# A change to a kernel

A Trainium2 kernel in Tile for eight cores. Each change is traced through the code before it is run; then its result is given, and at the end why.

## The inputs

From the reference program:

~~~python
D_MODEL = 1024
BATCH = 1
SEQ = 1024
DEPTH = 1
GRID_W = 64
CTX_LEN = 256
MIX_W = D_MODEL
F_GROUPS = 4
F_DIM = D_MODEL // 8
FOURIER_W = F_GROUPS * F_DIM
GDN_HEADS = 4
GDN_DK = D_MODEL // 8
GDN_DV = D_MODEL // 8
QK_W = GDN_HEADS * GDN_DK
V_W = GDN_HEADS * GDN_DV
IN_W = FOURIER_W + 2 * QK_W + 2 * V_W + 4 * GDN_HEADS
SHORT_CONV = 3
CHUNK = 64
D_FF = ((8 * D_MODEL // 3 + 127) // 128) * 128
EPS = 1e-6
kernel_name = "hybrid_fourier_gdn_convglu_dit"
_drawn_inputs = setup_float32
def setup_float32(seed: int = 0) -> dict:
    key = jax.random.key(0)
    ks = jax.random.split(key, 20)
    f32 = jnp.float32
    def nrm(k, shape, s):
        return jax.random.normal(k, shape, f32) * s
    L = DEPTH
    x = nrm(ks[0], (BATCH, SEQ, D_MODEL), 1.0)
    c = nrm(ks[1], (BATCH, D_MODEL), 1.0)
    ctx = nrm(ks[2], (BATCH, CTX_LEN, D_MODEL), 1.0)
    c_ctx = nrm(ks[3], (D_MODEL,), 1.0)
    w_ada = nrm(ks[4], (L, D_MODEL, 6 * D_MODEL), 0.5 * D_MODEL ** -0.5)
    b_ada = nrm(ks[5], (L, 6 * D_MODEL), 0.02)
    g_pre_mix = 1.0 + nrm(ks[6], (L, D_MODEL), 0.1)
    g_post_mix = 1.0 + nrm(ks[7], (L, D_MODEL), 0.1)
    g_pre_ffn = 1.0 + nrm(ks[8], (L, D_MODEL), 0.1)
    g_post_ffn = 1.0 + nrm(ks[9], (L, D_MODEL), 0.1)
    w_in = nrm(ks[10], (L, D_MODEL, IN_W), D_MODEL ** -0.5)
    w_qkv_conv = nrm(ks[11], (L, SHORT_CONV, 2 * QK_W + V_W), SHORT_CONV ** -0.5)
    a_log = jnp.log(jax.random.uniform(ks[12], (L, 2, GDN_HEADS), f32, minval=1.0, maxval=16.0))
    dt = jnp.exp(jax.random.uniform(ks[13], (L, 2, GDN_HEADS), f32,
                                    minval=math.log(1e-3), maxval=math.log(1e-1)))
    dt_bias = dt + jnp.log(-jnp.expm1(-dt))
    g_gdn = 1.0 + nrm(ks[14], (L, GDN_DV), 0.1)
    w_fourier = nrm(ks[15], (L, F_GROUPS, F_DIM, F_DIM), F_DIM ** -0.5)
    w_out = nrm(ks[16], (L, MIX_W, D_MODEL), MIX_W ** -0.5)
    w_up = nrm(ks[17], (L, D_MODEL, 2 * D_FF), D_MODEL ** -0.5)
    w_dwc = nrm(ks[18], (L, 3, 3, D_FF), 1.0 / 3.0)
    w_down = nrm(ks[19], (L, D_FF, D_MODEL), D_FF ** -0.5)
    return {"x": x, "c": c, "ctx": ctx, "c_ctx": c_ctx, "w_ada": w_ada, "b_ada": b_ada,
            "g_pre_mix": g_pre_mix, "g_post_mix": g_post_mix, "g_pre_ffn": g_pre_ffn,
            "g_post_ffn": g_post_ffn, "w_in": w_in, "w_qkv_conv": w_qkv_conv, "a_log": a_log,
            "dt_bias": dt_bias, "g_gdn": g_gdn, "w_fourier": w_fourier, "w_out": w_out,
            "w_up": w_up, "w_dwc": w_dwc, "w_down": w_down}
def setup_float32(seed=0):
    import zlib
    import numpy as np
    out = dict(_drawn_inputs(seed))
    spreads = {}
    factors = {'ctx': 19.384, 'c_ctx': 21.404, 'g_gdn': 2.798}
    for name, (base, spread) in spreads.items():
        noise = np.random.default_rng([zlib.crc32(name.encode()), seed]).standard_normal(out[name].shape)
        drawn = base * np.exp(spread * noise) if base else spread * noise
        out[name] = __import__('jax').numpy.asarray(drawn.astype(out[name].dtype))
    for name, factor in factors.items():
        out[name] = (out[name] * factor).astype(out[name].dtype)
    return out
def setup_inputs():
    return {k: jnp.asarray(v).astype(jnp.bfloat16) for k, v in setup_float32(0).items()}
~~~

## The kernel

This version passes the check below. Parts that the changes do not touch are left out, as marked.

~~~python
import numpy as np
import ml_dtypes
from concourse import mybir
import concourse.bass as bass
BF = mybir.dt.bfloat16
F32 = mybir.dt.float32
ACT = mybir.ActivationFunctionType
ALU = mybir.AluOpType
G = [list(range(8))]
NC = 10
CT = (128, 128, 96)
LEVELS = (2, 4, 8, 16, 32, 64)
def input_shard_spec():
    return {
        "a_log": (None, "hbm", ("core_a", "core_b")),
        "dt_bias": (None, "hbm", ("core_a", "core_b")),
        "w_dwc": (None, None, None, ("core_a", "core_b", "hbm")),
    }
def _bf(a):
    return np.ascontiguousarray(a.astype(np.float32).astype(ml_dtypes.bfloat16))
def _constants():
    i = np.arange(128)
    ident = np.eye(128)
# ... lines 24 to 38 left out
    lv = []
# ... lines 40 to 50 left out
def kernel(tc, ins, outs):
# ... lines 52 to 63 left out
    mm = nc.tensor.matmul
    V, S, P = nc.vector, nc.scalar, nc.gpsimd
    ld = nc.sync.dma_start
    def T(pool, shape, dt=BF, name=None, tag="", bufs=None, offset=None):
        kw = {} if offset is None else {"offset": offset}
        return pool.tile(shape, dt, name=name, tag=tag or name, bufs=bufs, **kw)
    with tc.sbuf_pool(name="cp", bufs=1) as cp, tc.sbuf_pool(name="xp", bufs=1) as xp, \
            tc.sbuf_pool(name="hp", bufs=1) as hp, tc.sbuf_pool(name="wp", bufs=1) as wp, \
            tc.psum_pool(name="pp", bufs=8) as pp:
        def ps(name="ps"):
            return pp.tile([128, 512], F32, name=name, tag="ps")
# ... lines 75 to 80 left out
        u_my = T(cp, [128, 512], BF, "u_my")
        u_all = T(cp, [128, 8, 512], BF, "u_all")
# ... lines 83 to 89 left out
        perm, ident = permt[:, 0:128], permt[:, 128:256]
# ... lines 91 to 94 left out
        ccos, csin = cbf[:, 128:256], cbf[:, 256:384]
        maskadd = cbf[:, 384:640]
        m1 = cbf[:, 640:768]
        lvm = [cbf[:, 768 + 64 * k:832 + 64 * k] for k in range(6)]
# ... lines 99 to 105 left out
        with tc.collective(replica_groups=G, shared_outs=[t[:] for t in [mod1_all, modc_all, mod2_all, u_all, orecv] + h2_all], sems=12) as cc:
            sems = list(cc.sems)
            def allgather(dst, src):
                sem = sems.pop()
                n = cc.remote_dma_broadcast_einops(dst, src, remote_sem=sem, repeat="R p f -> S p R f")
                cc.wait_inc(sem, n, acquire=[dst])
            def alltoall(dst, src):
                sem = sems.pop()
                n = cc.remote_dma_broadcast_einops(dst, src, remote_sem=sem, rearrange="R p S f -> S p R f")
                cc.wait_inc(sem, n, acquire=[dst])
            c2r = T(cp, [128, 2, 8], BF, "c2r")
            ld(out=c2r[:, 0, :], in_=ins["c"][0].rearrange("(p k) -> p k", p=128))
# ... lines 118 to 126 left out
            def ldx(c):
                src, n, i = (ctx, 2, c) if c < 2 else (x, 8, c - 2)
                ld(out=xt[c][:], in_=src[0][bass.ds((dd * (n - 1 - 2 * i) + i) * 128, 128), :])
# ... lines 130 to 191 left out
            ET = T(wp, [128, NC, 256], BF, "ET", offset=43008)
            chunks = ((0, 256, 1), (256, 512, 259), (768, 512, 771))
            def rstd(dst, src, n, w):
                V.tensor_scalar(dst, src, 1.0 / n, 1e-6, op0=ALU.mult, op1=ALU.add)
                P.tensor_tensor(dst, dst, mhalf.broadcast_to([128, w]), op=ALU.pow)
            def sumsq(src, col, act):
                if act:
                    S.activation(junk[:], src, ACT.Square, accum_out=ss[:, col:col + 1])
                else:
                    V.scalar_tensor_tensor(junk2[:], src, 1.0, src, op0=ALU.mult, op1=ALU.mult, accum_out=ss[:, col:col + 1])
            def rst(c):
                rstd(rs[:, c:c + 2], ss[:, c:c + 2], 1024, 2)
            def diag(c):
                Pd = T(cp, [128, 128], BF, "Pd", bufs=3)
                V.tensor_scalar(Pd[:], perm, rs[:, c:c + 1], None, op0=ALU.mult)
                return Pd
            def turn(c, Pd):
                for k0 in (0, 4):
                    pt = ps("pt")
                    for k in range(4):
                        mm(pt[:, k * 128:(k + 1) * 128], xt[c][:, (k0 + k) * 128:(k0 + k + 1) * 128], Pd[:], start=True, stop=True)
                    dst = hT[:, k0:k0 + 4, c * 128:(c + 1) * 128]
                    srcv = pt[:].rearrange("p (k t) -> p k t", k=4)
                    (V.tensor_copy if k0 == 0 else S.copy)(dst, srcv)
            def scale_weights(s, ks):
                for k in ks:
                    V.tensor_scalar(ws[s][:, k, :], wqkv[:, k, :, :].rearrange("p t n -> p (t n)"), A1[:, k, s:s + 1], None, op0=ALU.mult)
            def project(ci, t):
                t0, n, r0 = chunks[ci]
                s = 1 if ci == 0 else 0
                pr = ps("pr")
                for k in range(8):
                    mm(pr[:, 0:n], ws[s][:, k, t * 128:(t + 1) * 128], hT[:, k, t0:t0 + n], start=k == 0, stop=k == 7)
                return pr
            def keep(ci, t, pr):
                t0, n, r0 = chunks[ci]
                s = 1 if ci == 0 else 0
                if t == 1:
                    V.tensor_scalar(rawp[:, t, r0:r0 + n], pr[:, 0:n], bias[:, 2 * t + s:2 * t + s + 1], None, op0=ALU.add)
                else:
                    S.activation(rawp[:, t, r0:r0 + n], pr[:, 0:n], ACT.Identity, bias=bias[:, 2 * t + s:2 * t + s + 1])
            ET_ = mybir.EngineType
            with tc.manual_schedule(engines={ET_.PE, ET_.Activation, ET_.DVE}):
# ... lines 235 to 304 left out
                sumsq(xt[8][:], 8, True)
                sumsq(xt[9][:], 9, False)
                rst(8)
                d6, d7 = diag(6), diag(7)
# ... lines 309 to 324 left out
                abv = pab[:, 0:20].rearrange("p (c w) -> p w c", w=2)
                V.tensor_tensor(y[:, :, 0:2], abv[:, :, 0:2], bias[:, 8:10].unsqueeze(2).broadcast_to([128, 2, 2]), op=ALU.add)
                V.tensor_tensor(y[:, :, 2:NC], abv[:, :, 2:NC], bias[:, 6:8].unsqueeze(2).broadcast_to([128, 2, 8]), op=ALU.add)
                ya = T(cp, [128, 2, NC], F32, "ya")
                S.activation(ya[:, 1, :], y[:, 1, :], ACT.Abs)
                S.activation(ya[:, 0, :], y[:, 0, :], ACT.Exp, scale=-1.0)
                S.activation(ya[:, 1, :], ya[:, 1, :], ACT.Exp, scale=-1.0)
                S.activation(ya[:, 1, :], ya[:, 1, :], ACT.Ln, bias=1.0)
                beta = T(cp, [128, NC], F32, "beta")
                V.tensor_scalar(beta[:], ya[:, 0, :], 1.0, None, op0=ALU.add)
                V.reciprocal(beta[:], beta[:])
                V.tensor_copy(cwf[:], cw[:])
                for t in range(3):
                    for j in range(3):
                        V.tensor_scalar(cdg[:, 3 * t + j, :], ident, cwf[:, t, j:j + 1], None, op0=ALU.mult)
                p20 = project(2, 1)
                V.scalar_tensor_tensor(ya[:, 1, :], y[:, 1, :], 0.0, ya[:, 1, :], op0=ALU.max, op1=ALU.add)
                gv = T(cp, [128, NC], F32, "gv")
                V.tensor_scalar(gv[:], ya[:, 1, :], nega[:], -1.0, op0=ALU.mult, op1=ALU.mult)
# ... lines 344 to 362 left out
                prb = prw[:].bitcast(BF)
                nc.tensor.transpose(prb[0:30, 0:128], Rs[:].rearrange("p s c -> p (s c)"), ident)
                Rr = T(cp, [30, 128], BF, "Rr")
                V.tensor_copy(Rr[:], prb[0:30, 0:128])
                cj = T(cp, [128, NC], F32, "cj")
                V.tensor_scalar(cj[:], gcc, -1.0, None, op0=ALU.mult)
                ex = T(cp, [128, 3, NC], F32, "ex")
                V.tensor_copy(ex[:, 0, :], gcc)
                V.tensor_tensor(ex[:, 1, :], gl, gcc, op=ALU.subtract)
                V.tensor_copy(ex[:, 2, :], gl)
                keep(2, 2, p22)
                S.activation(ex[:], ex[:], ACT.Exp)
                V.tensor_scalar(ex[:, 0, :], ex[:, 0, :], -1.0, None, op0=ALU.mult)
            sumsq(xo[:], 10, False)
            rstd(rs[:, 10:11], ss[:, 10:11], 1024, 1)
            eqT = T(xp, [128, NC, 128], BF, "eqT", offset=16384)
            def decays(c):
                pe = ps("pe")
                mm(pe[:, 0:384], sel[0:30, c, :], Rr[:].unsqueeze(1).broadcast_to([30, 3, 128]), start=True, stop=False)
                mm(pe[:, 0:256], ident, maskadd, start=False, stop=True)
                S.activation(ET[:, c, :], pe[:, 0:256], ACT.Exp, bias=cj[:, c:c + 1])
                S.activation(eqT[:, c, :], pe[:, 256:384], ACT.Exp)
            sse = T(cp, [128, NC, 2], F32, "sse")
# ... lines 386 to 389 left out
            V.memset(sm[:, 7:8], 0.5)
            expo = sm[:, 6:8]
            sq = T(cp, [128, NC, 2, 128], BF, "sq")
            def silu2(dst, src, tag, view=lambda a: a):
                th = T(cp, [128, 512], F32, "th", tag=tag)
                n = src.shape[-1]
                S.activation(th[:, 0:n], src, ACT.Tanh, scale=0.5)
                V.scalar_tensor_tensor(dst, view(th[:, 0:n]), 1.0, view(src), op0=ALU.add, op1=ALU.mult)
            def conv(ci):
                t0, n, r0 = chunks[ci]
                c0, c1 = t0 // 128, (t0 + n) // 128
                for t in (1, 0, 2):
                    pc = ps("pc")
                    for j in range(3):
                        mm(pc[:, 0:n], cdg[:, 3 * t + j, :], rawp[:, t, r0 - 1 + j:r0 - 1 + j + n], start=j == 0, stop=j == 2)
                    dst = vT[:, c0:c1, :] if t == 2 else kq[:, c0:c1, t, :]
                    silu2(dst, pc[:, 0:n], ("junk", "junk2")[(t + ci) % 2], lambda a: a.rearrange("p (c t) -> p c t", t=128))
                V.tensor_tensor(sq[:, c0:c1], kq[:, c0:c1], kq[:, c0:c1], op=ALU.mult)
            def norms(ci):
                t0, n, r0 = chunks[ci]
                c0, c1 = t0 // 128, (t0 + n) // 128
                pg = ps("pg")
                for c in range(c0, c1):
                    for w in range(2):
                        mm(pg[:, 2 * (c - c0) + w:2 * (c - c0) + w + 1], sq[:, c, w, :], onesb[:, 0:1], start=True, stop=True)
                pgv = pg[:, 0:2 * (c1 - c0)].rearrange("p (c w) -> p c w", w=2)
                V.tensor_scalar(sse[:, c0:c1, 1], pgv[:, :, 1], 0.25, 1e-6, op0=ALU.mult, op1=ALU.add)
                V.tensor_scalar(sse[:, c0:c1, 0], pgv[:, :, 0], 128.0, 512e-6, op0=ALU.mult, op1=ALU.add)
                V.reciprocal(cb[:, c0:c1], sse[:, c0:c1, 1])
                V.scalar_tensor_tensor(cb[:, c0:c1], cb[:, c0:c1], 0.25, beta[:, c0:c1], op0=ALU.mult, op1=ALU.mult)
                V.tensor_tensor(kd[:, c0:c1], ex[:, 1, c0:c1], cb[:, c0:c1], op=ALU.mult)
                P.tensor_tensor(prt[:, c0:c1, :], sse[:, c0:c1, :], expo.unsqueeze(1).broadcast_to([128, c1 - c0, 2]), op=ALU.pow)
            conv(0)
            for c in range(4):
                decays(c)
            conv(1)
            norms(0)
            conv(2)
            norms(1)
            for c in range(4, NC):
                decays(c)
            norms(2)
            Pdo = T(cp, [128, 128], BF, "Pd", bufs=3)
            V.tensor_scalar(Pdo[:], ident, rs[:, 10:11], None, op0=ALU.mult)
            for k0 in (0, 4):
                pt = ps("pt")
                for k in range(4):
                    mm(pt[:, k * 128:(k + 1) * 128], xo[:, (k0 + k) * 128:(k0 + k + 1) * 128], Pdo[:], start=True, stop=True)
                for k in range(4):
                    V.tensor_scalar(hTo[:, k0 + k, :], pt[:, k * 128:(k + 1) * 128], A1[:, k0 + k, 0:1], B1[:, k0 + k, 0:1], op0=ALU.mult, op1=ALU.add)
            pu = ps("pu")
            for k in range(8):
                mm(pu[:], hTo[:, k, :], wu[:, k, :], start=k == 0, stop=k == 7)
            V.tensor_copy(u_my[:], pu[:])
            allgather(u_all[:], u_my[:])
            zs = T(cp, [128, 512], BF, "zs")
            pz = ps("pz")
            for k in range(8):
                mm(pz[:], hTo[:, k, :], wz[:, k, :], start=k == 0, stop=k == 7)
            silu2(zs[:], pz[:], "junk")
            wadac = T(cp, [128, 8, 256], BF, "wadac", tag="wada1")
            ld(out=wadac[:], in_=ins["w_ada"][0][:, bass.ds(pid * 256 + 3072, 256)].rearrange("(p k) n -> p k n", p=128))
            wout = [T(xp, [128, 1024], BF, f"wout{k}", offset=2048 * k) for k in range(8)]
            for k in range(8):
                ld(out=wout[k][:], in_=ins["w_out"][0][k * 128:(k + 1) * 128, :])
            wup = T(cp, [128, 2, 8, 352], BF, "wup")
            for t in (1, 0):
                ld(out=wup[:, t], in_=ins["w_up"][0][:, bass.ds(pid * 352 + 2816 * t, 352)].rearrange("(k p) n -> p k n", p=128))
            GA = T(cp, [128, NC, 3, 128], BF, "GA")
            F = T(cp, [128, NC, 2, 128], BF, "F")
            QD = T(cp, [128, NC, 128], BF, "QD")
            UW = T(cp, [128, NC, 2, 128], BF, "UW", tag="sq")
            Xl = [T(hp, [128, NC, 128], BF, f"X{i}", offset=2560 * i) for i in range(6)]
            MT = T(hp, [128, NC, 128], BF, "MT", offset=15360)
            RT = T(hp, [128, NC, 128], BF, "RT", offset=17920)
            TT = T(cp, [128, NC, 128], BF, "TT", tag="hTo")
            Tm = T(cp, [128, NC, 128], BF, "Tm")
            for i in range(6):
                P.memset(Xl[i][:], 0.0)
            def prep(c):
                pk = ps("pk")
                mm(pk[:, 0:256], kq[:, c, 1, :], kq[:, c, :, :], start=True, stop=True)
                V.scalar_tensor_tensor(GA[:, c, 1:3, :], pk[:, 0:256].rearrange("p (a b) -> p a b", a=2), cb[:, c:c + 1], ET[:, c, :].rearrange("p (a b) -> p a b", a=2), op0=ALU.mult, op1=ALU.mult)
                P.tensor_tensor(QD[:, c, :], kq[:, c, 0, :], eqT[:, c, :], op=ALU.mult)
                pkt = ps("pkt")
                pkb = pkt[:].bitcast(BF)
                nc.tensor.transpose(pkb[:, 0:128], kq[:, c, 1, :], ident)
                nc.tensor.transpose(pkb[:, 128:256], vT[:, c, :], ident)
                S.activation(F[:, c, 0, :], pkb[:, 128:256], ACT.Copy, scale=prt[:, c, 1:2])
                V.tensor_scalar(F[:, c, 1, :], pkb[:, 0:128], ex[:, 0, c:c + 1], None, op0=ALU.mult)
                S.activation(GA[:, c, 0, :], pkb[:, 0:128], ACT.Copy, scale=kd[:, c:c + 1])
            state, ready, done = [None], set(), [0]
            def scan(c):
                Sp = state[0]
                if c < NC - 1:
                    pst = ps("pst")
                    mm(pst[:, 0:128], GA[:, c, 0, :], UW[:, c, 0, :], start=True, stop=c == 0)
                    if c:
                        mm(pst[:, 0:128], MT[:, c, :], Sp[:], start=False, stop=True)
                    Sn = T(cp, [128, 128], BF, "Sn", bufs=3)
                    V.tensor_copy(Sn[:], pst[:, 0:128])
                    state[0] = Sn
                if c >= 2:
                    po = ps("po")
                    mm(po[:, 0:128], GA[:, c, 1, :], UW[:, c, 0, :], start=True, stop=False)
                    mm(po[:, 0:128], RT[:, c, :], Sp[:], start=False, stop=True)
                    i = c - 2
                    S.activation(osend[:, bass.ds(dd * (7 - 2 * i) + i, 1), :], po[:, 0:128].unsqueeze(1), ACT.Copy, scale=prt[:, c, 0:1])
            def batch(b0, nb):
                flat = lambda t: t[:, b0:b0 + nb, :].rearrange("p c t -> p (c t)")
                def cols(t, s, h):
                    return t[:, b0:b0 + nb, :].rearrange("p c (b o s) -> p c b o s", o=2, s=s)[:, :, :, h, :]
                def col1(t, c, s, h):
                    return t[:, b0 + c, :].rearrange("p (b o s) -> p b o s", o=2, s=s)[:, :, h, :]
                for c in range(nb):
                    prep(b0 + c)
                    yield
                v3 = lambda t: t[:, b0:b0 + nb, :]
                bcm = lambda m: m.unsqueeze(1).broadcast_to([128, nb, 128])
                V.tensor_tensor(v3(TT), GA[:, b0:b0 + nb, 2, :], bcm(m1), op=ALU.mult)
                V.tensor_tensor(v3(TT), v3(TT), bcm(ident), op=ALU.add)
                ptt = ps("ptt")
                ptb = ptt[:].bitcast(BF)
                for c in range(nb):
                    nc.tensor.transpose(ptb[:, c * 128:(c + 1) * 128], TT[:, b0 + c, :], ident)
                S.copy(v3(Tm), ptb[:, 0:nb * 128].rearrange("p (c t) -> p c t", c=nb))
                yield
                for lv, s in enumerate(LEVELS):
                    X = Xl[lv]
                    px = ps("px")
                    pv4 = lambda t: t[:, 0:nb * 64].rearrange("p (c b s) -> p c b s", c=nb, s=s)
                    for c in range(nb):
                        mm(px[:, c * 64:(c + 1) * 64], GA[:, b0 + c, 2, :], col1(Tm, c, s, 0), start=True, stop=True)
                    V.tensor_tensor(cols(X, s, 0), pv4(px), lvm[lv].rearrange("p (b s) -> p b s", s=s).unsqueeze(1).broadcast_to([128, nb, 64 // s, s]), op=ALU.mult)
                    yield
                    pdt = ps("pdt")
                    for c in range(nb):
                        mm(pdt[:, c * 64:(c + 1) * 64], X[:, b0 + c, :], col1(TT, c, s, 1), start=True, stop=True)
                    if lv < 5:
                        pd = ps("pd")
                        for c in range(nb):
                            mm(pd[:, c * 64:(c + 1) * 64], TT[:, b0 + c, :], col1(X, c, s, 0), start=True, stop=False)
                            mm(pd[:, c * 64:(c + 1) * 64], ident, col1(Tm, c, s, 0), start=False, stop=True)
                        S.copy(cols(Tm, s, 0), pv4(pd))
                    V.tensor_tensor(cols(TT, s, 1), pv4(pdt), cols(TT, s, 1), op=ALU.add)
                    yield
                for c in range(b0, b0 + nb):
                    puw = ps("puw")
                    mm(puw[:, 0:256], TT[:, c, :], F[:, c, :, :], start=True, stop=True)
                    S.copy(UW[:, c, :, :], puw[:, 0:256].rearrange("p (a b) -> p a b", a=2))
                    yield
                    pw = ps("pw")
                    mm(pw[:, 0:256], UW[:, c, 1, :], GA[:, c, 0:2, :], start=True, stop=False)
                    mm(pw[:, 128:256], ident, QD[:, c, :], start=False, stop=True)
                    V.scalar_tensor_tensor(MT[:, c, :], ident, ex[:, 2, c:c + 1], pw[:, 0:128], op0=ALU.mult, op1=ALU.add)
                    S.copy(RT[:, c, :], pw[:, 128:256])
                    ready.add(c)
                    while done[0] in ready:
                        scan(done[0])
                        done[0] += 1
                    yield
            yTf = T(cp, [128, 4, 128], BF, "yTf")
            yTd = T(cp, [128, 4, 128], BF, "yTd")
            bc = T(cp, [128, 2, 1024], BF, "bc")
            A2 = T(cp, [128, 8], F32, "A2")
            B2 = T(cp, [128, 8], F32, "B2")
            AB = T(cp, [128, 2, 512], BF, "AB", tag="junk2")
            def filler():
                V.scalar_tensor_tensor(zs[:].rearrange("p (h e) -> p h e", h=4), zs[:].rearrange("p (h e) -> p h e", h=4), 0.5, gg[:].unsqueeze(1).broadcast_to([128, 4, 128]), op0=ALU.mult, op1=ALU.mult)
                pmc = ps("pmc")
                for j in range(2):
                    for k in range(8):
                        mm(pmc[:, j:j + 1], wadac[:, k, j * 128:(j + 1) * 128], c2[:, k, 0:1], start=k == 0, stop=k == 7)
                V.tensor_copy(modc[:], pmc[:, 0:2])
                allgather(modc_all[:], modc[:])
                wadar = T(cp, [128, 8, 256], BF, "wadar", tag="wada1")
                ld(out=wadar[:], in_=ins["w_ada"][0][:, bass.ds((pid // 4) * 2048 + pid * 256 + 2048, 256)].rearrange("(p k) n -> p k n", p=128))
                yield
                pb2 = ps("pb2")
                mm(pb2[:, 0:24], brow[:, 1, :], ident[0:24, 0:24], start=True, stop=True)
                V.tensor_copy(bcol[:, 1, :], pb2[:, 0:24])
                yield
                for t, tab in ((0, ccos), (1, csin)):
                    pf = ps("pf")
                    mm(pf[:], tab, wf[:].rearrange("m g d -> m (g d)"), start=True, stop=True)
                    S.copy(AB[:, t, :], pf[:])
                    yield
                for gi in range(4):
                    pl = ps("pl")
                    for r in range(8):
                        mm(pl[:, 0:256], u_all[:, r, gi * 128:(gi + 1) * 128], cst[:, r, :], start=r == 0, stop=r == 7)
                    cl = T(cp, [128, 256], BF, "cl", bufs=2)
                    V.tensor_copy(cl[:], pl[:, 0:256])
                    yield
                    py = ps("py")
                    mm(py[:, 0:128], AB[:, 0, gi * 128:(gi + 1) * 128], cl[:, 0:128], start=True, stop=False)
                    mm(py[:, 0:128], AB[:, 1, gi * 128:(gi + 1) * 128], cl[:, 128:256], start=False, stop=True)
                    V.tensor_copy(yTf[:, gi, :], py[:, 0:128])
                    yield
                pm2 = ps("pm2")
                for k in range(8):
                    mm(pm2[0:2, 0:256], c2[:, k, 0:1].broadcast_to([128, 2]), wadar[:, k, :], start=k == 0, stop=k == 7)
                m2 = T(cp, [2, 256], F32, "m2")
                V.tensor_tensor(m2[:], pm2[0:2, 0:256], b2[:], op=ALU.add)
                pgt = ps("pgt")
                mm(pgt[0:2, 0:256], permt[0:8, 256:257].broadcast_to([8, 2]), g8[:], start=True, stop=True)
                V.tensor_tensor(mod2[:], m2[:], pgt[0:2, 0:256], op=ALU.mult)
                allgather(mod2_all[:], mod2[:])
                yield
                mcv = modc_all[:].rearrange("p r j -> p (r j)")
                V.tensor_tensor(B2[:], mcv[:, 0:8], bcol[:, 1, 0:8], op=ALU.add)
                V.tensor_tensor(A2[:], mcv[:, 8:16], bcol[:, 1, 8:16], op=ALU.add)
                V.scalar_tensor_tensor(A2[:], A2[:], 1.0, bcol[:, 1, 16:24], op0=ALU.add, op1=ALU.mult)
                yield
                for r in range(4):
                    pbc = ps("pbc")
                    mm(pbc[:], onesb[0:1, :], mod2_all[0:1, 2 * r:2 * r + 2, :], start=True, stop=True)
                    S.copy(bc[:, r // 2, (r % 2) * 512:(r % 2 + 1) * 512], pbc[:])
                    yield
            gens = {"a": batch(0, 4), "b": batch(4, 4), "c": batch(8, 2), "f": filler()}
            start = {"a": 0, "b": 4, "c": 8, "f": 6}
            rnd = 0
            while gens:
                for key in list(gens):
                    if rnd >= start[key]:
                        try:
                            next(gens[key])
                        except StopIteration:
                            del gens[key]
                rnd += 1
            alltoall(orecv[:], osend[:])
            wdn = [T(wp, [128, 3, 1024], BF, f"wdn{r}", offset=6144 * r) for r in range(8)]
            wd = ins["w_down"][0].rearrange("(r n) m -> n r m", r=8)
# ... lines 623 to 627 left out
            for n in range(2):
                for k in range(4):
                    mm(pys[n][:], yTf[:, k, :], wout[k][:, n * 512:(n + 1) * 512], start=k == 0, stop=False)
            po2 = ps("po2")
            ov = orecv[:].rearrange("p (h d) e -> p h d e", d=2)
            mm(po2[:], ident, ov[:, :, 0, :], start=True, stop=False)
            mm(po2[:], anti, ov[:, :, 1, :], start=False, stop=True)
            oss = T(cp, [128, 8], F32, "oss")
            junk = T(cp, [128, 1024], BF, "junkb", tag="junk")
            osb = T(cp, [128, 512], BF, "osb", tag="u_my")
            for h in range(4):
                sl = slice(h * 128, (h + 1) * 128)
                if h % 2 == 0:
                    S.activation(junk[:, sl], po2[:, sl], ACT.Square, accum_out=oss[:, h:h + 1])
                else:
                    V.tensor_tensor(osb[:, sl], po2[:, sl], zs[:, sl], op=ALU.mult)
            for h in (1, 3, 0, 2):
                sl = slice(h * 128, (h + 1) * 128)
                if h % 2 == 1:
                    S.activation(junk[:, sl], po2[:, sl], ACT.Square, accum_out=oss[:, h:h + 1])
                else:
                    V.tensor_tensor(osb[:, sl], po2[:, sl], zs[:, sl], op=ALU.mult)
            rstd(oss[:, 4:8], oss[:, 0:4], 128, 4)
            pot = ps("pot")
            for h in range(4):
                Po = T(cp, [128, 128], BF, f"Po{h}", tag="Pd", bufs=3)
                if h % 2 == 0:
                    V.tensor_scalar(Po[:], ident, oss[:, 4 + h:5 + h], None, op0=ALU.mult)
                else:
                    S.activation(Po[:], ident, ACT.Copy, scale=oss[:, 4 + h:5 + h])
                mm(pot[:, h * 128:(h + 1) * 128], osb[:, h * 128:(h + 1) * 128], Po[:], start=True, stop=True)
            S.copy(yTd[:, 0:2, :], pot[:, 0:256].rearrange("p (h t) -> p h t", h=2))
            V.tensor_copy(yTd[:, 2:4, :], pot[:, 256:512].rearrange("p (h t) -> p h t", h=2))
            x2 = T(cp, [128, 1024], F32, "x2", tag="kq")
            x2b = T(cp, [128, 1024], BF, "x2b", tag="junk2")
            yg = T(cp, [128, 2, 512], F32, "yg", tag="F")
            st = T(cp, [128, 16], F32, "st")
            for n in range(2):
                for k in range(4):
                    mm(pys[n][:], yTd[:, k, :], wout[4 + k][:, n * 512:(n + 1) * 512], start=False, stop=k == 3)
            def residual(acc, gain, old, new, col):
                for n in range(2):
                    sl = slice(n * 512, (n + 1) * 512)
                    S.activation(junk[:, sl], acc[n][:], ACT.Square, accum_out=st[:, col + n:col + n + 1])
                    V.tensor_tensor(yg[:, n, :], acc[n][:], gain[:, sl], op=ALU.mult)
                V.tensor_tensor(st[:, col:col + 1], st[:, col:col + 1], st[:, col + 1:col + 2], op=ALU.add)
                rstd(st[:, col + 2:col + 3], st[:, col:col + 1], 1024, 1)
                for n in range(2):
                    sl = slice(n * 512, (n + 1) * 512)
                    V.scalar_tensor_tensor(new(n), yg[:, n, :], st[:, col + 2:col + 3], old[:, sl], op0=ALU.mult, op1=ALU.add)
                    yield n
            for n in residual(pys, G1, xo, lambda n: x2b[:, n * 512:(n + 1) * 512], 0):
                sl = slice(n * 512, (n + 1) * 512)
                S.activation(junk[:, sl], x2b[:, sl], ACT.Square, accum_out=st[:, 4 + n:5 + n])
            V.tensor_tensor(st[:, 4:5], st[:, 4:5], st[:, 5:6], op=ALU.add)
            rstd(st[:, 6:7], st[:, 4:5], 1024, 1)
            Pd2 = T(cp, [128, 128], BF, "Pd", bufs=3)
            V.tensor_scalar(Pd2[:], ident, st[:, 6:7], None, op0=ALU.mult)
            for hf in range(2):
                pt = ps("pt")
                for k in range(4):
                    kk = 4 * hf + k
                    mm(pt[:, k * 128:(k + 1) * 128], x2b[:, kk * 128:(kk + 1) * 128], Pd2[:], start=True, stop=True)
                for k in range(4):
                    kk = 4 * hf + k
                    if k % 2 == 0:
                        V.tensor_scalar(h2[hf][:, k, :], pt[:, k * 128:(k + 1) * 128], A2[:, kk:kk + 1], B2[:, kk:kk + 1], op0=ALU.mult, op1=ALU.add)
                    else:
                        S.activation(h2[hf][:, k, :], pt[:, k * 128:(k + 1) * 128], ACT.Identity, scale=A2[:, kk:kk + 1], bias=B2[:, kk:kk + 1])
                allgather(h2_all[hf][:].rearrange("p r k t -> p r (k t)"), h2[hf][:].rearrange("p k t -> p (k t)"))
            S.activation(sm[:, 2:3], h2[1][:, 3, 0:1], ACT.Silu)
            for n in range(2):
                sl = slice(n * 512, (n + 1) * 512)
                V.scalar_tensor_tensor(x2[:, sl], yg[:, n, :], st[:, 2:3], xo[:, sl], op0=ALU.mult, op1=ALU.add)
            dwc = T(cp, [128, 3, 9], F32, "dwc")
            dwd = T(cp, [128, 27, 128], BF, "dwd", tag="GA")
            gp = [T(hp, [128, 18, 66], BF, f"gp{ct}", offset=2560 * ct) for ct in range(3)]
            val = [T(hp, [128, 2, 512], BF, f"val{ct}", offset=7680 + 2560 * ct) for ct in range(3)]
            asend = [T(xp, [128, 8, 128], BF, f"asend{ct}", offset=16384 + 2048 * ct) if ct < 2 else T(cp, [128, 8, 128], BF, "asend2", tag="hTo") for ct in range(3)]
            for ct in range(3):
                n = CT[ct]
                pd9 = ps("pd9")
                mm(pd9[0:n, 0:9], dwr[:, ct * 128:ct * 128 + n], ident[0:9, 0:9], start=True, stop=True)
                V.tensor_copy(dwc[0:n, ct, :], pd9[0:n, 0:9])
                P.memset(gp[ct][:], 0.0)
                for k in range(9):
                    V.tensor_scalar(dwd[0:n, 9 * ct + k, 0:n], ident[0:n, 0:n], dwc[0:n, ct, k:k + 1], None, op0=ALU.mult)
            P.memset(asend[2][96:128], 0.0)
            def up(ct):
                n = CT[ct]
                banks = [[ps("pg_"), ps("pg_")], [ps("pv_"), ps("pv_")]]
                for kh in range(2):
                    for t in (1, 0):
                        for hf in range(2):
                            for k in range(4):
                                mm(banks[1 - t][hf][0:n, :], wup[:, t, 4 * kh + k, ct * 128:ct * 128 + n], h2_all[kh][:, 4 * hf:4 * hf + 4, k, :], start=kh + k == 0, stop=kh == 1 and k == 3)
                for hf in range(2):
                    S.copy(gp[ct][0:n, 1 + 8 * hf:9 + 8 * hf, 1:65], banks[0][hf][0:n, :].rearrange("p (r w) -> p r w", w=64))
                for hf in range(2):
                    V.tensor_copy(val[ct][0:n, hf, :], banks[1][hf][0:n, :])
            def gate(ct):
                n = CT[ct]
                for hf in range(2):
                    pc_ = ps("pc_")
                    for k in range(9):
                        dy, dx = k // 3, k % 3
                        mm(pc_[0:n, :], dwd[0:n, 9 * ct + k, 0:n], gp[ct][0:n, 8 * hf + dy:8 * hf + dy + 8, dx:dx + 64], start=k == 0, stop=k == 8)
                    sg = T(cp, [128, 512], BF, "sg", tag=("QD", "Tm")[hf])
                    S.activation(sg[0:n, :], pc_[0:n, :], ACT.Silu)
                    V.tensor_tensor(asend[ct][0:n, 4 * hf:4 * hf + 4, :], sg[0:n, :].rearrange("p (s t) -> p s t", s=4), val[ct][0:n, hf, :].rearrange("p (s t) -> p s t", s=4), op=ALU.mult)
                alltoall(arecv[ct], asend[ct][:])
# ... lines 739 to 757 left out
~~~

## The check

Each version is built for the chip and then run in the instruction-level simulator with its race detector on. The run must end, and the outputs must be finite and agree with the reference within bounds. A version can fail by a data race, a semaphore race, a deadlock, NaN or inf, wrong values, a read of memory that it has not written, or a refusal by the build. The simulator fills memory that was never written with NaN and refuses most reads of bytes that still belong to an earlier tile. Tile gives a tile its slot at its first write; tiles of one tag take their slots in the order in which the code first writes them, while other ready work may be reordered; a deadlock over slots is found when the kernel is built.

## Change 1, to the kernel above

~~~diff
--- before.py
+++ after.py
@@ -399,6 +399,8 @@
                 t0, n, r0 = chunks[ci]
                 c0, c1 = t0 // 128, (t0 + n) // 128
                 for t in (1, 0, 2):
+                    if t != 1:
+                        yield
                     pc = ps("pc")
                     for j in range(3):
                         mm(pc[:, 0:n], cdg[:, 3 * t + j, :], rawp[:, t, r0 - 1 + j:r0 - 1 + j + n], start=j == 0, stop=j == 2)
@@ -419,34 +421,22 @@
                 V.scalar_tensor_tensor(cb[:, c0:c1], cb[:, c0:c1], 0.25, beta[:, c0:c1], op0=ALU.mult, op1=ALU.mult)
                 V.tensor_tensor(kd[:, c0:c1], ex[:, 1, c0:c1], cb[:, c0:c1], op=ALU.mult)
                 P.tensor_tensor(prt[:, c0:c1, :], sse[:, c0:c1, :], expo.unsqueeze(1).broadcast_to([128, c1 - c0, 2]), op=ALU.pow)
-            conv(0)
-            for c in range(4):
+            for ci in range(2):
+                for _ in conv(ci):
+                    pass
+            norms(0)
+            norms(1)
+            for c in range(6):
                 decays(c)
-            conv(1)
-            norms(0)
-            conv(2)
-            norms(1)
-            for c in range(4, NC):
-                decays(c)
-            norms(2)
-            Pdo = T(cp, [128, 128], BF, "Pd", bufs=3)
-            V.tensor_scalar(Pdo[:], ident, rs[:, 10:11], None, op0=ALU.mult)
-            for k0 in (0, 4):
-                pt = ps("pt")
-                for k in range(4):
-                    mm(pt[:, k * 128:(k + 1) * 128], xo[:, (k0 + k) * 128:(k0 + k + 1) * 128], Pdo[:], start=True, stop=True)
-                for k in range(4):
-                    V.tensor_scalar(hTo[:, k0 + k, :], pt[:, k * 128:(k + 1) * 128], A1[:, k0 + k, 0:1], B1[:, k0 + k, 0:1], op0=ALU.mult, op1=ALU.add)
-            pu = ps("pu")
-            for k in range(8):
-                mm(pu[:], hTo[:, k, :], wu[:, k, :], start=k == 0, stop=k == 7)
-            V.tensor_copy(u_my[:], pu[:])
-            allgather(u_all[:], u_my[:])
-            zs = T(cp, [128, 512], BF, "zs")
-            pz = ps("pz")
-            for k in range(8):
-                mm(pz[:], hTo[:, k, :], wz[:, k, :], start=k == 0, stop=k == 7)
-            silu2(zs[:], pz[:], "junk")
+            def front():
+                yield from conv(2)
+                yield
+                norms(2)
+                yield
+                for c in range(6, NC):
+                    decays(c)
+                    if c % 2:
+                        yield
             wadac = T(cp, [128, 8, 256], BF, "wadac", tag="wada1")
             ld(out=wadac[:], in_=ins["w_ada"][0][:, bass.ds(pid * 256 + 3072, 256)].rearrange("(p k) n -> p k n", p=128))
             wout = [T(xp, [128, 1024], BF, f"wout{k}", offset=2048 * k) for k in range(8)]
@@ -495,17 +485,14 @@
                     mm(po[:, 0:128], RT[:, c, :], Sp[:], start=False, stop=True)
                     i = c - 2
                     S.activation(osend[:, bass.ds(dd * (7 - 2 * i) + i, 1), :], po[:, 0:128].unsqueeze(1), ACT.Copy, scale=prt[:, c, 0:1])
-            def batch(b0, nb):
-                flat = lambda t: t[:, b0:b0 + nb, :].rearrange("p c t -> p (c t)")
-                def cols(t, s, h):
-                    return t[:, b0:b0 + nb, :].rearrange("p c (b o s) -> p c b o s", o=2, s=s)[:, :, :, h, :]
-                def col1(t, c, s, h):
-                    return t[:, b0 + c, :].rearrange("p (b o s) -> p b o s", o=2, s=s)[:, :, h, :]
+            def batch(b0, nb, add):
+                v3 = lambda t: t[:, b0:b0 + nb, :]
+                bcm = lambda m: m.unsqueeze(1).broadcast_to([128, nb, 128])
+                half = lambda t, s, h: v3(t).rearrange("p c (b o s) -> p c b o s", o=2, s=s)[:, :, :, h, :]
+                one = lambda t, c, s, h: t[:, b0 + c, :].rearrange("p (b o s) -> p b o s", o=2, s=s)[:, :, h, :]
                 for c in range(nb):
                     prep(b0 + c)
                     yield
-                v3 = lambda t: t[:, b0:b0 + nb, :]
-                bcm = lambda m: m.unsqueeze(1).broadcast_to([128, nb, 128])
                 V.tensor_tensor(v3(TT), GA[:, b0:b0 + nb, 2, :], bcm(m1), op=ALU.mult)
                 V.tensor_tensor(v3(TT), v3(TT), bcm(ident), op=ALU.add)
                 ptt = ps("ptt")
@@ -519,43 +506,90 @@
                     px = ps("px")
                     pv4 = lambda t: t[:, 0:nb * 64].rearrange("p (c b s) -> p c b s", c=nb, s=s)
                     for c in range(nb):
-                        mm(px[:, c * 64:(c + 1) * 64], GA[:, b0 + c, 2, :], col1(Tm, c, s, 0), start=True, stop=True)
-                    V.tensor_tensor(cols(X, s, 0), pv4(px), lvm[lv].rearrange("p (b s) -> p b s", s=s).unsqueeze(1).broadcast_to([128, nb, 64 // s, s]), op=ALU.mult)
+                        mm(px[:, c * 64:(c + 1) * 64], GA[:, b0 + c, 2, :], one(Tm, c, s, 0), start=True, stop=True)
+                    V.tensor_tensor(half(X, s, 0), pv4(px), lvm[lv].rearrange("p (b s) -> p b s", s=s).unsqueeze(1).broadcast_to([128, nb, 64 // s, s]), op=ALU.mult)
                     yield
                     pdt = ps("pdt")
                     for c in range(nb):
-                        mm(pdt[:, c * 64:(c + 1) * 64], X[:, b0 + c, :], col1(TT, c, s, 1), start=True, stop=True)
+                        mm(pdt[:, c * 64:(c + 1) * 64], X[:, b0 + c, :], one(TT, c, s, 1), start=True, stop=add)
+                        if not add:
+                            mm(pdt[:, c * 64:(c + 1) * 64], ident, one(TT, c, s, 1), start=False, stop=True)
                     if lv < 5:
                         pd = ps("pd")
                         for c in range(nb):
-                            mm(pd[:, c * 64:(c + 1) * 64], TT[:, b0 + c, :], col1(X, c, s, 0), start=True, stop=False)
-                            mm(pd[:, c * 64:(c + 1) * 64], ident, col1(Tm, c, s, 0), start=False, stop=True)
-                        S.copy(cols(Tm, s, 0), pv4(pd))
-                    V.tensor_tensor(cols(TT, s, 1), pv4(pdt), cols(TT, s, 1), op=ALU.add)
-                    yield
-                for c in range(b0, b0 + nb):
+                            mm(pd[:, c * 64:(c + 1) * 64], TT[:, b0 + c, :], one(X, c, s, 0), start=True, stop=False)
+                            mm(pd[:, c * 64:(c + 1) * 64], ident, one(Tm, c, s, 0), start=False, stop=True)
+                        S.copy(half(Tm, s, 0), pv4(pd))
+                    if add:
+                        V.tensor_tensor(half(TT, s, 1), pv4(pdt), half(TT, s, 1), op=ALU.add)
+                    else:
+                        S.copy(half(TT, s, 1), pv4(pdt))
+                    yield
+                def uw(c):
                     puw = ps("puw")
-                    mm(puw[:, 0:256], TT[:, c, :], F[:, c, :, :], start=True, stop=True)
-                    S.copy(UW[:, c, :, :], puw[:, 0:256].rearrange("p (a b) -> p a b", a=2))
-                    yield
+                    for e in range(2):
+                        mm(puw[:, 256 * e:256 * e + 256], TT[:, c + e, :], F[:, c + e, :, :], start=True, stop=True)
+                    dst, srcv = UW[:, c:c + 2, :, :], puw[:].rearrange("p (c a b) -> p c a b", c=2, a=2)
+                    (S.copy if c % 4 else V.tensor_copy)(dst, srcv)
+                def mr(c):
                     pw = ps("pw")
-                    mm(pw[:, 0:256], UW[:, c, 1, :], GA[:, c, 0:2, :], start=True, stop=False)
-                    mm(pw[:, 128:256], ident, QD[:, c, :], start=False, stop=True)
-                    V.scalar_tensor_tensor(MT[:, c, :], ident, ex[:, 2, c:c + 1], pw[:, 0:128], op0=ALU.mult, op1=ALU.add)
-                    S.copy(RT[:, c, :], pw[:, 128:256])
-                    ready.add(c)
+                    for e in range(2):
+                        mm(pw[:, 256 * e:256 * e + 256], UW[:, c + e, 1, :], GA[:, c + e, 0:2, :], start=True, stop=False)
+                        mm(pw[:, 256 * e + 128:256 * e + 256], ident, QD[:, c + e, :], start=False, stop=True)
+                    for e in range(2):
+                        V.scalar_tensor_tensor(MT[:, c + e, :], ident, ex[:, 2, c + e:c + e + 1], pw[:, 256 * e:256 * e + 128], op0=ALU.mult, op1=ALU.add)
+                    S.copy(RT[:, c:c + 2, :], pw[:].rearrange("p (c a b) -> p c a b", c=2, a=2)[:, :, 1, :])
+                def go(c):
+                    ready.update((c, c + 1))
                     while done[0] in ready:
                         scan(done[0])
                         done[0] += 1
-                    yield
+                pairs = list(range(b0, b0 + nb, 2))
+                uw(pairs[0])
+                yield
+                for i, c in enumerate(pairs):
+                    if i + 1 < len(pairs):
+                        uw(pairs[i + 1])
+                    mr(c)
+                    yield
+                    if i:
+                        go(pairs[i - 1])
+                        yield
+                go(pairs[-1])
             yTf = T(cp, [128, 4, 128], BF, "yTf")
             yTd = T(cp, [128, 4, 128], BF, "yTd")
             bc = T(cp, [128, 2, 1024], BF, "bc")
             A2 = T(cp, [128, 8], F32, "A2")
             B2 = T(cp, [128, 8], F32, "B2")
             AB = T(cp, [128, 2, 512], BF, "AB", tag="junk2")
+            zs = T(cp, [128, 512], BF, "zs")
             def filler():
-                V.scalar_tensor_tensor(zs[:].rearrange("p (h e) -> p h e", h=4), zs[:].rearrange("p (h e) -> p h e", h=4), 0.5, gg[:].unsqueeze(1).broadcast_to([128, 4, 128]), op0=ALU.mult, op1=ALU.mult)
+                Pdo = T(cp, [128, 128], BF, "Pd", bufs=3)
+                V.tensor_scalar(Pdo[:], ident, rs[:, 10:11], None, op0=ALU.mult)
+                for k0 in (0, 4):
+                    pt = ps("pt")
+                    for k in range(4):
+                        mm(pt[:, k * 128:(k + 1) * 128], xo[:, (k0 + k) * 128:(k0 + k + 1) * 128], Pdo[:], start=True, stop=True)
+                    for k in range(4):
+                        kk = k0 + k
+                        if k % 2:
+                            V.tensor_scalar(hTo[:, kk, :], pt[:, k * 128:(k + 1) * 128], A1[:, kk, 0:1], B1[:, kk, 0:1], op0=ALU.mult, op1=ALU.add)
+                        else:
+                            S.activation(hTo[:, kk, :], pt[:, k * 128:(k + 1) * 128], ACT.Identity, scale=A1[:, kk, 0:1], bias=B1[:, kk, 0:1])
+                    yield
+                pu = ps("pu")
+                for k in range(8):
+                    mm(pu[:], hTo[:, k, :], wu[:, k, :], start=k == 0, stop=k == 7)
+                    if k == 3:
+                        yield
+                S.copy(u_my[:], pu[:])
+                allgather(u_all[:], u_my[:])
+                yield
+                for t, tab in ((0, ccos), (1, csin)):
+                    pf = ps("pf")
+                    mm(pf[:], tab, wf[:].rearrange("m g d -> m (g d)"), start=True, stop=True)
+                    S.copy(AB[:, t, :], pf[:])
+                    yield
                 pmc = ps("pmc")
                 for j in range(2):
                     for k in range(8):
@@ -569,11 +603,6 @@
                 mm(pb2[:, 0:24], brow[:, 1, :], ident[0:24, 0:24], start=True, stop=True)
                 V.tensor_copy(bcol[:, 1, :], pb2[:, 0:24])
                 yield
-                for t, tab in ((0, ccos), (1, csin)):
-                    pf = ps("pf")
-                    mm(pf[:], tab, wf[:].rearrange("m g d -> m (g d)"), start=True, stop=True)
-                    S.copy(AB[:, t, :], pf[:])
-                    yield
                 for gi in range(4):
                     pl = ps("pl")
                     for r in range(8):
@@ -596,6 +625,14 @@
                 V.tensor_tensor(mod2[:], m2[:], pgt[0:2, 0:256], op=ALU.mult)
                 allgather(mod2_all[:], mod2[:])
                 yield
+                pz = ps("pz")
+                for k in range(8):
+                    mm(pz[:], hTo[:, k, :], wz[:, k, :], start=k == 0, stop=k == 7)
+                    if k == 3:
+                        yield
+                silu2(zs[:], pz[:], "junk")
+                V.scalar_tensor_tensor(zs[:].rearrange("p (h e) -> p h e", h=4), zs[:].rearrange("p (h e) -> p h e", h=4), 0.5, gg[:].unsqueeze(1).broadcast_to([128, 4, 128]), op0=ALU.mult, op1=ALU.mult)
+                yield
                 mcv = modc_all[:].rearrange("p r j -> p (r j)")
                 V.tensor_tensor(B2[:], mcv[:, 0:8], bcol[:, 1, 0:8], op=ALU.add)
                 V.tensor_tensor(A2[:], mcv[:, 8:16], bcol[:, 1, 8:16], op=ALU.add)
@@ -606,8 +643,8 @@
                     mm(pbc[:], onesb[0:1, :], mod2_all[0:1, 2 * r:2 * r + 2, :], start=True, stop=True)
                     S.copy(bc[:, r // 2, (r % 2) * 512:(r % 2 + 1) * 512], pbc[:])
                     yield
-            gens = {"a": batch(0, 4), "b": batch(4, 4), "c": batch(8, 2), "f": filler()}
-            start = {"a": 0, "b": 4, "c": 8, "f": 6}
+            gens = {"a": batch(0, 6, True), "front": front(), "b": batch(6, 4, False), "f": filler()}
+            start = {"a": 0, "front": 0, "b": 7, "f": 8}
             rnd = 0
             while gens:
                 for key in list(gens):
~~~

### Trace

1. The diff, hunk by hunk.
 - `conv` becomes a generator that yields before t=0 and t=2.
 - The straight run of convs, norms and decays becomes convs 0 and 1, norms 0 and 1 and decays 0 to 5. The rest moves into `front()`.
 - The block that writes `hTo`, `u_my` and `zs` is removed from before the scan and re-appears in `filler()`.
 - `batch(b0, nb, add)` takes 6 or 4 chunks. It touches ptt, px, pdt and pd, and an `add=False` path uses identity matmuls.
 - `uw`, `mr` and `go` work on chunk pairs in whole-bank `puw` and `pw`.
 - `zs` is declared later. The `AB` loop moves earlier in `filler`, and pz with the zs scaling moves near its end.
 - The schedule is now a and front at round 0, b at 7, f at 8.

2. Conv as generator. `for _ in conv(ci): pass` drains ci=0 and 1, so the closing `sq` write runs. `yield from conv(2)` runs t=1 in round 0, t=0 in round 1, and t=2 with `sq` in round 2. norms(2) falls in round 3. The decays loop yields on odd c, so c=6,7 run in round 4 and c=8,9 in round 5. Batch b begins prep(6) in round 7, after ET, eqT, cb, kd and prt for chunks 6 to 9 have been written. norms(0) and norms(1) cover chunks 0 to 5, which is what batch a's preps read. Every producer precedes its reader.

3. Does the wider batch overflow a bank? For nb=6, ptb uses 768 bf16 columns, 1536 bytes of the 2048. px, pdt and pd use 384 fp32 columns, 1536 bytes. For pairs, puw and pw use 512 columns, exactly 2048 bytes. In `pw`, e=0 starts, its identity matmul closes it, and only then does e=1 start. The Trainium skill's PSUM page says a `first_mm` clears the bits of the whole bank. Group 0 is already complete by then and its data stays, so the sums hold.

4. The `add=False` path. For each c, pdt gets X·TT with start=True, then ident·TT half with start=False on the same 64 columns, one c after another. No group is open when the next starts. `S.copy(half(TT, s, 1), pv4(pdt))` then gives the same sum as the vector add. pd reads all of TT earlier in the code than that copy, so the dependence keeps the old value for it. Values agree.

5. Pairs. Batch a has pairs 0, 2, 4: uw(0); uw(2), mr(0); uw(4), mr(2), go(0); mr(4), go(2); finally go(4). Batch b has pairs 6 and 8: uw(6); uw(8), mr(6); mr(8), go(6); go(8). `done` advances only over consecutive ready chunks, so scan sees state in order and all ten run. `Sn` has three slots, and each state is last read by the next chunk's scan. This closes.

6. Tags with moved first writes. UW uses tag "sq". `sq` is last read in norms(2), round 3, and UW is first written after batch a's levels, far later. AB uses "junk2", whose last conv use is round 2, so its write in `filler` comes after. `zs` is written by silu2 and then scaled in the same step, and is read only after the loop. None of these turns the order round.

7. Tag "hTo". The line `TT = T(cp, [128, NC, 128], BF, "TT", tag="hTo")` is untouched, and `asend2`, shape [128, 8, 128], uses the same tag in `cp`. The declaration of `hTo` is in left-out lines. The helper sets `tag or name`, and the tag is spelled with that tile's name. asend2's shape is also the one `hTo` is indexed with. `cp` has bufs=1, so the evidence is one slot shared by hTo, TT and asend2. Before the change all of hTo's writes and its last read (pz) preceded TT's first write. Which comes first now?

8. Rounds counted. Batch a yields after each of 6 preps, rounds 0 to 5. Round 6 runs `V.tensor_tensor(v3(TT), GA[...], bcm(m1), ...)`, the first TT write. Filler starts at round 8 and there writes `hTo[:, kk, :]` for k0=0, then k0=4 in round 9. pu begins in round 10. TT therefore takes the slot first, and hTo must wait for TT's release.

9. When is TT released? After every accessor. Batch a runs its levels in rounds 7 to 18 and reads TT in uw after that. Batch b preps in rounds 7 to 10, writes TT in round 11, runs levels in rounds 12 to 23, and reads TT in uw(6) and uw(8) in rounds 24 and 25. All of these come later in the code than hTo's first write in round 8.

10. Could the scheduler run batch b ahead and free TT, since b does not read hTo? Other ready work may be reordered, but every one of those TT readers writes a `ps` tile, and all PSUM tiles share tag "ps" with 8 slots, first written in code order. The tile `pu` is first written by `mm(pu[:], hTo[:, k, :], wu[:, k, :], ...)` in round 10, which needs hTo. The px, pdt, ptt and puw tiles of later rounds, batch b's whole inversion among them, come behind pu in that order. In addition the two `pt` tiles keep their banks until hTo can be written.

11. The cycle: the hTo write waits for TT's slot. TT's release waits for uw(8) of batch b. uw(8)'s `puw` must follow `pu` in tag "ps". `pu` waits for hTo. Nothing outside the loop breaks it. If a hidden line wrote hTo before TT, TT would instead wait for hTo's last read by pz, which follows pu and batch a's later PSUM tiles in `filler`, and the cycle would merely turn the other way.

12. Remaining places. `S.activation(hTo..., ACT.Identity, scale=A1..., bias=B1...)` takes per-partition operands and a PSUM source, legal on ScalarE. `S.copy(u_my[:], pu[:])` is legal too. u_all is read after the allgather's wait. wout overlays xt, whose reads end before the scan, and hTo reads `xo`, not xt.

13. Weighing. Arithmetic, banks and pair order hold. The one fault found is the slot order of tag "hTo" reversed by moving hTo's writers behind TT's first write, closed into a cycle by the ordered "ps" tag. It holds on every schedule and would be met when the kernel is built, ahead of any value. The only doubt is hTo's unseen declaration. The forecast is a slot deadlock.

Verdict before the run: it deadlocks (chance of passing: 9 in 100).

### Result

The version deadlocked.

~~~text
concourse.bass_interp.DeadlockException: Deadlock detected!
Tile wadar_1263 (needed by I-1264, InstDMACopy from kernel.py::600) is waiting for a slot of tag 'wada1' of pool 'cp' (bufs=1); all of that tag's slots are held by wadac_830.
Tile gp0_1790 (needed by I-1802, InstMemset from kernel.py::749) is waiting for a slot of tag 'gp0' (without tag= or offset=, a tile's tag is its name) of pool 'hp' (bufs=1); live tiles on the bytes of that tag's free slots: X0_855.
Tile gp1_1791 (needed by I-1815, InstMemset from kernel.py::749) is waiting for a slot of tag 'gp1' (without tag= or offset=, a tile's tag is its name) of pool 'hp' (bufs=1); live tiles on the bytes of that tag's free slots: X1_856.
Tile gp2_1792 (needed by I-1828, InstMemset from kernel.py::749) is waiting for a slot of tag 'gp2' (without tag= or offset=, a tile's tag is its name) of pool 'hp' (bufs=1); live tiles on the bytes of that tag's free slots: X2_857.
Tile wdn3_1673 (needed by I-1684, InstDMACopy from kernel.py::661) is waiting for a slot of tag 'wdn3' (without tag= or offset=, a tile's tag is its name) of pool 'wp' (bufs=1); live tiles on the bytes of that tag's free slots: wu_180.
Tile wdn4_1674 (needed by I-1686, InstDMACopy from kernel.py::661) is waiting for a slot of tag 'wdn4' (without tag= or offset=, a tile's tag is its name) of pool 'wp' (bufs=1); live tiles on the bytes of that tag's free slots: wu_180, wz_181.
Tile wdn5_1675 (needed by I-1688, InstDMACopy from kernel.py::661) is waiting for a slot of tag 'wdn5' (without tag= or offset=, a tile's tag is its name) of pool 'wp' (bufs=1); live tiles on the bytes of that tag's free slots: wz_181.
Tile hTo_197 (needed by I-1062, InstActivation from kernel.py::578) is waiting for a slot of tag 'hTo' (without tag= or offset=, a tile's tag is its name) of pool 'cp' (bufs=1); all of that tag's slots are held by TT_863.
If the tiles on a line above must be live at the same time, raise bufs= for their tag or give some of them another tag.
[cut]
~~~

## Trying a fix

Steps 8 to 11 found this: `hTo_197`, needed by I-1062, waits while `TT_863` holds the only `hTo` slot; the `wadar`, `gp` and `wdn` lines follow from it. `TT` needs bytes other than `hTo`'s; `wdn0`'s bytes, absent from the uncut lines, are likely free.

~~~diff
--- before.py
+++ after.py
@@ -453,5 +453,5 @@
             MT = T(hp, [128, NC, 128], BF, "MT", offset=15360)
             RT = T(hp, [128, NC, 128], BF, "RT", offset=17920)
-            TT = T(cp, [128, NC, 128], BF, "TT", tag="hTo")
+            TT = T(wp, [128, NC, 128], BF, "TT", offset=0)
             Tm = T(cp, [128, NC, 128], BF, "Tm")
             for i in range(6):
~~~

`hTo` no longer waits for `TT`, so `pu` and the PSUM tiles behind it can proceed. `TT` takes 2560 bytes of `wp`, inside the 6144 of `wdn0`, whose load waits for the last `TT` read and feeds nothing in the loop. The risk is an unseen tile on bytes 0 to 2559 that is still read late; the message names no such holder, but it is cut. A pass is likely. Chance of passing: 85 in 100.

The patched version passed the check.

The run confirms that moving `TT` off the `hTo` slot removes the deadlock, and that bytes 0 to 2559 of `wp` can serve; the try guessed at the left-out tiles there. The patched version was not run on a chip. The patch cures the fault and keeps the change. In return the `wdn0` load now waits for the last `TT` read. A slot of `TT`'s own in `cp` is another place, if space allows.

## Why change 1 failed

The deciding rule, that a tile takes its slot at its first write, is stated under "The check". In the kernel before the change the `hTo` writes and its two readers, `pu` and `pz`, preceded the first `TT` write, which protected the shared one-slot tag. The message does not name the closing edge; it is likely the order of tag `ps`, as step 11 has it.

On a chip. The build stops while the instructions are being ordered, so no program exists and nothing reaches a chip.

The trace in hindsight. Steps 8 to 11 decided it, and the message confirms the wait.

Step 6: `"junk2", whose last conv use is round 2` is false. In conv(2) only t=1 gives (1+2)%2=1, so the last use is in round 0.

Step 9: "All of these come later in the code than hTo's first write in round 8" is false for batch a's level work and batch b's preps in rounds 7 and 8, which the loop issues before that write; batch a's first level accesses to `TT` are in round 8.

Step 10: "every one of those TT readers writes a `ps` tile" is false: in both batches `V.tensor_tensor(v3(TT), v3(TT), bcm(ident), op=ALU.add)` reads and writes `TT` with no `ps` tile, and batch a's vector add in `half(TT, s, 1)` reads a PSUM tile and writes `TT`. The last readers, in `uw`, do write `ps` tiles.

Step 7 rested on a left-out declaration; the message settles the tag and bufs=1. Step 12 on `xt` rested on left-out lines. No second fault was named, and the patched version passed with only the placement of `TT` changed, so none was hidden from the check.

To carry over. When a change moves a tile's writers past other work, list every tile that shares its tag, compare the order of first writes with the last reads against the number of slots, and check whether the holder's later accesses wait for the waiter, directly or through another ordered tag such as `ps`.
